# A change to a kernel

A Trainium2 kernel in raw Bass. Each change is traced through the code before it is run; then its result is given, and at the end why.

## The inputs

From the reference program:

~~~python
D_MODEL = 1024
BATCH = 1
SEQ = 256
DEPTH = 2
GRID_W = 64
RET_HEADS = 4
RET_DK = 128
RET_DV = 256
NA_HEADS = 16
NA_DH = 64
NA_WIN_ROWS = 8
NA_WIN_COLS = 16
ML_HEADS = 4
ML_DK = 128
ML_DV = 256
ML_CONV_W = 5
CHUNK = 128
D_FF = -(-8 * D_MODEL // (3 * 256)) * 256
ROPE_BASE = 10000.0
EPS = 1e-6
N_BRANCH = 3
RET_QK = RET_HEADS * RET_DK
RET_V = RET_HEADS * RET_DV
NA_W = NA_HEADS * NA_DH
ML_QK = ML_HEADS * ML_DK
ML_V = ML_HEADS * ML_DV
IN_SPLITS = (RET_QK, RET_QK, RET_V, RET_V, NA_W, NA_W, NA_W, ML_QK, ML_QK, ML_V, ML_V, 4 * ML_HEADS, N_BRANCH * D_MODEL)
IN_W = sum(IN_SPLITS)
kernel_name = "hybrid_retention_natten_mlstm_encoder"
_drawn_inputs = setup_inputs
def setup_inputs(seed: int = 0) -> dict:
    key = jax.random.key(seed)
    ks = jax.random.split(key, 24)
    f32 = jnp.float32
    def nrm(k, shape, scale):
        return jax.random.normal(k, shape, f32) * scale
    x = nrm(ks[0], (BATCH, SEQ, D_MODEL), 1.0)
    norm1_g = 1.0 + nrm(ks[1], (DEPTH, D_MODEL), 0.02)
    w_in = nrm(ks[2], (DEPTH, D_MODEL, IN_W), D_MODEL ** -0.5)
    gate_b = nrm(ks[3], (DEPTH, N_BRANCH * D_MODEL), 0.02)
    ret_base = jnp.log(2.0 ** (5.0 + jnp.arange(RET_HEADS, dtype=f32)) - 1.0)
    ret_decay_logit = ret_base[None, None, :] + nrm(ks[4], (DEPTH, 2, RET_HEADS), 0.1)
    na_rpb = nrm(ks[5], (DEPTH, NA_HEADS, 2 * NA_WIN_ROWS - 1, 2 * NA_WIN_COLS - 1), 0.02)
    ml_conv_w = nrm(ks[6], (DEPTH, ML_CONV_W, 2 * ML_QK), ML_CONV_W ** -0.5)
    ml_conv_b = nrm(ks[7], (DEPTH, 2 * ML_QK), 0.02)
    i_bias = nrm(ks[8], (DEPTH, 2, 1, ML_HEADS), 0.1)
    f_bias = jnp.linspace(3.0, 6.0, ML_HEADS, dtype=f32)[None, None, None, :] + nrm(ks[9], (DEPTH, 2, 1, ML_HEADS), 0.1)
    ml_gate_b = jnp.concatenate([i_bias, f_bias], axis=2)
    ml_norm_g = 1.0 + nrm(ks[10], (DEPTH, ML_V), 0.02)
    w_ret_o = nrm(ks[11], (DEPTH, RET_V, D_MODEL), RET_V ** -0.5)
    w_na_o = nrm(ks[12], (DEPTH, NA_W, D_MODEL), NA_W ** -0.5)
    w_ml_o = nrm(ks[13], (DEPTH, ML_V, D_MODEL), ML_V ** -0.5)
    w_out = nrm(ks[14], (DEPTH, D_MODEL, D_MODEL), D_MODEL ** -0.5)
    norm2_g = 1.0 + nrm(ks[15], (DEPTH, D_MODEL), 0.02)
    w_ffn_up = nrm(ks[16], (DEPTH, D_MODEL, 2 * D_FF), D_MODEL ** -0.5)
    w_ffn_down = nrm(ks[17], (DEPTH, D_FF, D_MODEL), D_FF ** -0.5)
    final_g = 1.0 + nrm(ks[18], (D_MODEL,), 0.02)
    return {"x": x, "norm1_g": norm1_g, "w_in": w_in, "gate_b": gate_b, "ret_decay_logit": ret_decay_logit,
            "na_rpb": na_rpb, "ml_conv_w": ml_conv_w, "ml_conv_b": ml_conv_b, "ml_gate_b": ml_gate_b,
            "ml_norm_g": ml_norm_g, "w_ret_o": w_ret_o, "w_na_o": w_na_o, "w_ml_o": w_ml_o, "w_out": w_out,
            "norm2_g": norm2_g, "w_ffn_up": w_ffn_up, "w_ffn_down": w_ffn_down, "final_g": final_g}
def setup_inputs(seed=0):
    import zlib
    import numpy as np
    out = dict(_drawn_inputs(seed))
    spreads = {}
    factors = {'gate_b': 8.0,
     'na_rpb': 35.311,
     'ml_conv_b': 7.303,
     'ml_norm_g': 6.225,
     'norm2_g': 2.674,
     'final_g': 8.469}
    for name, (base, spread) in spreads.items():
        noise = np.random.default_rng([zlib.crc32(name.encode()), seed]).standard_normal(out[name].shape)
        drawn = base * np.exp(spread * noise) if base else spread * noise
        out[name] = __import__('jax').numpy.asarray(drawn.astype(out[name].dtype))
    for name, factor in factors.items():
        out[name] = (out[name] * factor).astype(out[name].dtype)
    return out
~~~

## The kernel

This version passes the check below. Parts that the changes do not touch are left out, as marked.

~~~python
from contextlib import ExitStack
import numpy as np
import concourse.bass as bass
from concourse import mybir
F32 = mybir.dt.float32
F32R = mybir.dt.float32r
ALU = mybir.AluOpType
ACT = mybir.ActivationFunctionType
AX_X = mybir.AxisListType.X
P = 128
T = 256
NT = T // P
D = 1024
KD = D // P
# ... lines 15 to 18 left out
RET_HEADS, NA_HEADS, ML_HEADS = 4, 16, 4
DK, DV, NA_DH = 128, 256, 64
CONV_W = 5
# ... lines 22 to 29 left out
UK = 2
UPG = KD // UK
RAW = 4
SPLIT = 3
IN_GROUPS = ([("nq", NQ), ("nq", NQ + N512), ("nk", NK), ("nk", NK + N512), ("nv", NV), ("nv", NV + N512),
# ... lines 35 to 39 left out
G_ML, G_MV, G_ROT, G_RV, G_MIX, G_MO, G_RG = 6, 8, 10, 12, 14, 20, 22
G_PROJ = len(IN_GROUPS)
BRANCHES = ("na", "ml", "ret")
G_OUT = G_PROJ + 2 * len(BRANCHES)
GROUPS = G_OUT + 2
GATE_OF = {"ret": 0, "na": 1, "ml": 2}
N_UP = FF // 256
UNITS = [("w", g, i) for g in range(GROUPS) for i in range(UPG)]
for c in range(N_UP + 1):
    UNITS += [("up", c, i) for i in range(UPG) if c < N_UP] + [("down", c - 1, i) for i in range(2) if c]
AT = {unit: v for v, unit in enumerate(UNITS)}
def last_of(g):
    return AT[("w", g, UPG - 1)]
# ... lines 53 to 58 stand in the diff
        after.setdefault(2 * slot + 1, []).append(step)
    put(1, "gate")
    put(3, "gate_rows")
    put(7, "gate_turn")
    for h in range(NA_HEADS):
        put(S_NA + h, "na_scores", h)
        after.setdefault(2 * (S_NA + h) + 2, []).append(("na_exp", h))
    for h in range(NA_HEADS):
        put(S_NA + h + 1, "na_prob", h)
        put(S_NA + h + 2, "na_turn", h)
        put(S_NA + h + 3, "na_values", h)
    for h in range(ML_HEADS):
# ... lines 71 to 84 stand in the diff
    for v in after:
# ... lines 86 to 104 stand in the diff
                use(0, what)
            elif what == "gate_turn":
                use(1, "gate_turn")
            elif what == "na_scores":
                use(0, "na_scores", i)
            elif what == "na_turn":
                use(1, "na_turn", i)
            elif what == "na_values" and i % 2 == 0:
                use(2 + i // 2 % 2, "na_values", i // 2)
            elif what == "ml_scores":
                use(0, "ml_scores", i)
                use(1, "ml_rows", i)
            elif what == "ml_values":
                use(2, "ml_values", i, step[2], 0)
                use(3, "ml_values", i, step[2], 1)
            elif what == "ret_scores":
                use(i % 2, "ret_scores", i)
# ... lines 122 to 130 stand in the diff
COL_NORM1, COL_NORM2, COL_ML, COL_CONV_W, COL_CONV_B = 0, 8, 16, 24, 64
COLUMN = {"norm1": COL_NORM1, "norm2": COL_NORM2, "ml": COL_ML}
BUFFER = {"norm1": 0, "na": 1, "ml": 0, "ret": 1, "merged": 0, "norm2": 1}
def trunk(nc, x_in, norm1_g, w_in, gate_b, ret_decay_logit, na_bias, ml_conv_w, ml_conv_b, ml_gate_b,
# ... lines 135 to 137 left out
    with ctx:
        def sb(name, shape, dtype=F32):
            return ctx.enter_context(nc.sbuf_tensor(name, shape, dtype))
        names = []
        def sem(name):
            s = ctx.enter_context(nc.semaphore(name))
            names.append((name, s))
            return s
        raw = sb("raw", [P, RAW, UK, N512])
        w_hi = sb("w_hi", [P, SPLIT, UK, N512], F32R)
        w_lo = sb("w_lo", [P, SPLIT, UK, N512], F32R)
        x = sb("x", [P, NT, D])
        turned_hi = sb("turned_hi", [P, 2, KD, T], F32R)
        turned_lo = sb("turned_lo", [P, 2, KD, T], F32R)
# ... lines 152 to 155 left out
        tok = sb("tok", [P, NT, D])
        region_a = sb("region_a", [P, 6144])
        region_b = sb("region_b", [P, 6144])
        gate_row = sb("gate_row", [P, 2, N512])
        conv_in = sb("conv_in", [P, 8, T + CONV_W - 1])
        conv_out = sb("conv_out", [P, 8, T])
        mv = sb("mv", [P, NT, ML_HEADS, DV + 1])
        rot = sb("rot", [P, NT, 2, RET_HEADS, DK])
        rv = sb("rv", [P, NT, D])
        small = sb("small", [P, 2048])
        wide = sb("wide", [P, NT, N512])
        ident = sb("ident", [P, P])
        cos = sb("cos", [P, NT, DK])
        sin = sb("sin", [P, NT, DK])
        window = sb("window", [P, GRID_W])
        spread = sb("spread", [16, 2, 64])
        cols_all = sb("cols_all", [P, DEPTH * N_COLS])
        cols = sb("cols", [P, N_COLS])
        gate_w_all = sb("gate_w_all", [P, DEPTH * KD * 16])
        gbias_all = sb("gbias_all", [64, DEPTH * 2])
        gbias = sb("gbias", [64, 2])
# ... lines 177 to 183 stand in the diff
        mixg = region_a[:, 0:6144].rearrange("p (n c) -> p n c", n=NT)
        bias = region_b[:, 0:6144].rearrange("p (h j c) -> p h j c", h=NA_HEADS, j=6)
        rgs = region_b[:, 0:2048].rearrange("p (n c) -> p n c", n=NT)
# ... lines 187 to 190 left out
        up_th = wide[:, :, :].rearrange("p s (n c) -> p s n c", n=NT)
        h_ml = conv_in[:, :, :].rearrange("p k c -> p (k c)")[:, 0:2048].rearrange("p (n c) -> p n c", n=NT)
        o_ret = rot[:, :, :, :, :].rearrange("p n a h d -> p n (a h d)")
# ... lines 194 to 198 left out
        up_s = small[:, 0:512].rearrange("p (n c) -> p n c", n=NT)
        up_v = small[:, 512:1536].rearrange("p (s n c) -> p s n c", s=2, n=NT)
        rows = small[0:N_COLS, 0:DEPTH * P].rearrange("p (l c) -> p l c", l=DEPTH)
        gw = tok[0:64, :, :].rearrange("p n c -> p (n c)").rearrange("p (s t) -> p s t", s=8)
        g_i, g_f, g_e, g_l, g_b, g_a, g_m, g_mt = (gw[:, i, :] for i in range(8))
        g_nm, g_one, g_raw = g_e, g_m, g_mt[0:16, :]
        ss, rstd = stat[:, 0:2], stat[:, 2:4]
        lg_raw, lg_e, lg_l = (small[:, 1024 + 16 * i:1040 + 16 * i] for i in range(3))
        na_max = stat[:, 4:8].rearrange("p (s n) -> p s n", s=2)
        na_sum = stat[:, 8:12].rearrange("p (s n) -> p s n", s=2)
        den = stat[:, 12:16].rearrange("p (d n) -> p d n", d=2)
        rden = stat[:, 16:20].rearrange("p (d n) -> p d n", d=2)
        bn = stat[:, 20:68].rearrange("p (g s) -> p g s", g=8)
# ... lines 212 to 217 stand in the diff
        unit_in = [sem(f"unit_in{i}") for i in range(RAW)]
        hi_ok, lo_ok = sem("hi_ok"), sem("lo_ok")
        unit_used = sem("unit_used")
        acc_read = [sem("acc_read0"), sem("acc_read1")]
        filled = [sem(f"filled{b}") for b in range(4)]
        read = [sem(f"read{b}") for b in range(4)]
        turn_hi = sem("turn_hi")
        bias_in, dist_in = sem("bias_in"), sem("dist_in")
        gate_row_in = [sem("gate_row_in0"), sem("gate_row_in1")]
# ... lines 227 to 232 stand in the diff
        g_abs, g_ln, g_rows = sem("g_abs"), sem("g_ln"), sem("g_rows")
        bias_ok = sem("bias_ok")
        na_soft = sem("na_soft")
# ... lines 236 to 242 left out
        y_ok = sem("y_ok")
# ... lines 244 to 246 left out
        branch_sum = sem("branch_sum")
        x_ok = sem("x_ok")
        up_tanh, up_v_ok = sem("up_tanh"), sem("up_v_ok")
# ... lines 250 to 262 left out
            eng.wait_ge(unit_used, v + 1)
        def wait_group(eng, g):
            wait_unit(eng, last_of(g))
        def wait_group_read(eng, g):
            eng.wait_ge(acc_read[g % 2], g // 2 + 1)
        def wait_filled(eng, *name):
            bank, n = USES[name]
            eng.wait_ge(filled[bank], n)
        def wait_read(eng, *name):
            bank, n = USES[name]
            eng.wait_ge(read[bank], n)
        def pair(g):
            return acc[:, 2 * (g % 2):2 * (g % 2) + 2, :]
        def pair_fm(g):
            return pair(g).rearrange("p b (k t) -> p (b k) t", t=T)
        def layer_end(eng, key):
# ... lines 279 to 281 left out
        class Steps:
            def __init__(self, eng, semaphore):
                self.eng, self.semaphore, self.n = eng, semaphore, 0
            def link(self, ins):
                self.n += 1
                ins.then_inc(self.semaphore, 1)
                self.eng.wait_ge(self.semaphore, self.n)
        @block.sync
        def _(sp):
# ... lines 291 to 308 left out
            with sp.Fori(0, DEPTH) as l:
                for v in range(len(UNITS)):
                    slot = v % RAW
# ... lines 312 to 315 left out
                    for i, src in enumerate(parts):
                        sp.dma_start(raw[:, slot, :, width * i:width * (i + 1)], src).then_inc(unit_in[slot], 16)
                sp.wait_ge(arrived, 4)
                for _, s in layer_sems:
                    sp.sem_clear(s)
                for e in go.values():
                    sp.sem_inc(e, 1)
            sp.dma_start(raw[:, 0, :, :], final_g.partition_broadcast(P).rearrange(
                "p (k c) -> p k c", k=2)).then_inc(final_g_in, 16)
            for n in range(NT):
                sp.wait_ge(fin_y, n + 1)
                sp.dma_start(out[0, n * P:(n + 1) * P, :], tok[:, n, :]).then_inc(out_sem, 16)
            sp.wait_ge(out_sem, 16 * NT)
        def unit_in_count(v):
            return sum(32 if UNITS[w][0] == "up" else 16 for w in range(v % RAW, v + 1, RAW))
        @block.tensor
        def _(pe):
            def begin(*name):
                bank, n = USES[name]
# ... lines 335 to 347 stand in the diff
                            ins = pe.transpose(mix[:, b, j * T + n * P:j * T + (n + 1) * P],
                                               src[:, n, c:c + P], ident[:])
                    ins.then_inc(filled[b], 1)
            def products(dst, left_hi, left_lo, right_hi, right_lo, first, last, **kw):
                pe.matmul(dst, left_hi, right_hi, start=first, stop=False, **kw)
                pe.matmul(dst, left_hi, right_lo, start=False, stop=False, **kw)
                return pe.matmul(dst, left_lo, right_hi, start=False, stop=last, **kw)
            def mixer(step):
                what, h = step[0], step[1] if len(step) > 1 else None
                if what == "gate":
                    b = begin("gate")
                    pe.wait_ge(gate_lo_ok, 1)
                    for k in range(KD):
                        ins = products(mix[0:16, b, 0:T], gate_hi[:, k, :], gate_lo[:, k, :],
                                       turned_hi[:, 0, k, :], turned_lo[:, 0, k, :], k == 0, k == KD - 1)
# ... lines 363 to 441 left out
                elif what == "ret_scores":
                    b = begin("ret_scores", h)
                    if h == 0:
                        for i in range(4):
                            wait_read(pe, "turn", "rot", i)
# ... lines 447 to 462 left out
                elif what == "turn":
                    if h == "rot":
# ... lines 465 to 473 stand in the diff
                    for j in range(2):
                        for n in range(NT):
                            ins = pe.transpose(mix[:, b, j * T + n * P:j * T + (n + 1) * P],
                                               up_v[:, h % 2, n, j * P:(j + 1) * P], ident[:])
                    ins.then_inc(filled[b], 1)
            def left_of(g):
                if g < G_PROJ:
                    return "norm1"
                return BRANCHES[(g - G_PROJ) // 2] if g < G_OUT else "merged"
# ... lines 483 to 486 left out
                                   ident[0:N_COLS, 0:N_COLS])
            ins.then_inc(pre_turn, 1)
# ... lines 489 to 495 stand in the diff
                    hi, lo = w_hi[:, slot, :, :], w_lo[:, slot, :, :]
                    if kind == "w":
# ... lines 498 to 504 left out
                        else:
                            wait_read(pe, "turn", name, i)
                        for k in range(UK):
                            kk = UK * i + k
                            if g >= G_PROJ or IN_GROUPS[g][0] not in FEATURE_MAJOR:
                                for n in range(NT):
                                    c = slice(n * P, (n + 1) * P)
                                    ins = products(pair(g)[:, n, :], turned_hi[:, buf, kk, c],
                                                   turned_lo[:, buf, kk, c], hi[:, k, :], lo[:, k, :],
                                                   kk == 0, kk == KD - 1)
                            else:
                                for j in range(4):
                                    c = slice(j * P, (j + 1) * P)
                                    ins = products(pair_fm(g)[:, j, :], hi[:, k, c], lo[:, k, c],
                                                   turned_hi[:, buf, kk, :], turned_lo[:, buf, kk, :],
                                                   kk == 0 and j % 2 == 0, kk == KD - 1,
                                                   skip_group_check=True)
                    elif kind == "up":
                        if i == 0:
                            for n in range(NT):
                                begin("up", g, n)
                        wait_read(pe, "turn", "norm2", i)
                        for k in range(UK):
# ... lines 528 to 534 stand in the diff
                            wait_group_read(pe, GROUPS - 2)
                            wait_group_read(pe, GROUPS - 1)
                        wait_read(pe, "up_turn", g)
                        for n in range(NT):
                            c = slice(n * P, (n + 1) * P)
                            for j in range(2):
                                ins = products(acc[:, 2 * n + j, :], up_hi[:, g % 2, i, c], up_lo[:, g % 2, i, c],
# ... lines 542 to 544 left out
                    for step in MIXER.get(v, []):
                        mixer(step)
                layer_end(pe, "pe")
        @block.scalar
        def _(act):
            steps = Steps(act, act_step)
            split_to = [0]
            def split(end):
                while split_to[0] < min(end, len(UNITS)):
                    v = split_to[0]
                    act.wait_ge(unit_in[v % RAW], unit_in_count(v))
                    if v >= SPLIT:
# ... lines 557 to 564 stand in the diff
                        act.activation(rot_T[:, 2 * b:2 * b + 2, :], src, ACT.Copy).then_inc(read[b], 1)
                        continue
                    dst = turned_hi[:, BUFFER[name], 2 * b:2 * b + 2, :]
                    if name in COLUMN:
                        if b == 0 and name == "norm1":
                            act.wait_ge(cols_ok, 1)
                        for j in range(2):
                            c = COLUMN[name] + 2 * b + j
                            ins = act.activation(dst[:, j, :], src[:, j, :], ACT.Copy, scale=cols[:, c:c + 1])
                    else:
                        ins = act.activation(dst, src, ACT.Copy, scale=0.5 if name == "merged" else 1.0)
                    ins.then_inc(turn_hi, 1)
            def squares(x_count):
                for n in range(NT):
                    if x_count:
                        act.wait_ge(x_ok, x_count)
                    junk = (wide_flat, small[:, 0:D])[n]
                    act.activation(junk, x[:, n, :], ACT.Square, accum_out=ss[:, n:n + 1]).then_inc(sumsq, 1)
            def group(g):
# ... lines 584 to 604 left out
                elif part == "mo":
# ... lines 606 to 608 left out
                    else:
                        act.wait_ge(y_ok, 1)
                    act.activation(wide[:], pair(g), ACT.Tanh, scale=0.5).then_inc(acc_read[g % 2], 1)
                elif part == "rg":
                    wait_group(act, g)
                    if g == G_RG:
                        act.wait_ge(y_ok, 2)
                    else:
                        wait_group_read(act, g - 1)
                    act.activation(wide[:], pair(g), ACT.Tanh, scale=0.5).then_inc(rg_th, 1)
                elif part == "mix":
# ... lines 620 to 625 left out
                    act.activation(part, part, ACT.Tanh, scale=0.5).then_inc(mix_th, 1)
            def mixer(step):
                what, h = step[0], step[1] if len(step) > 1 else None
                if what == "gate":
                    wait_filled(act, "gate")
                    b = USES[("gate",)][0]
                    act.activation(g_raw, mix[0:16, b, 0:T], ACT.Copy).then_inc(read[b], 1)
# ... lines 633 to 636 left out
                elif what == "gate_turn":
# ... lines 638 to 640 left out
                    act.activation(emt[:], mix[:, b, 2 * 64:4 * 64].rearrange("p (n r) -> p n r", n=NT),
                                   ACT.Exp, scale=-1.0).then_inc(read[b], 1)
# ... lines 643 to 648 left out
                elif what == "na_turn":
                    wait_filled(act, "na_turn", h)
                    b = USES[("na_turn", h)][0]
                    act.activation(na_pT[:, h % 2, :, :], mix[:, b, :].rearrange("p (k c) -> p k c", k=NT),
                                   ACT.Copy).then_inc(read[b], 1)
                elif what == "na_values" and h % 2:
                    p = h // 2
                    wait_filled(act, "na_values", p)
                    act.activation(turned_hi[:, 1, p, :], mix[:, USES[("na_values", p)][0], 0:T],
                                   ACT.Copy).then_inc(turn_hi, 1)
                elif what == "ml_scores":
                    wait_filled(act, "ml_rows", h)
                    b = USES[("ml_rows", h)][0]
# ... lines 662 to 669 left out
                    ins.then_inc(read[b], 1)
                elif what == "ret_values":
                    wait_filled(act, "ret_values", h)
                    b = USES[("ret_values", h)][0]
# ... lines 674 to 682 stand in the diff
                    if h >= 2:
                        wait_unit(act, AT[("down", h - 2, 1)])
                    act.activation(up_hi[:, h % 2, :, :], mix[:, b, :].rearrange("p (k t) -> p k t", k=2),
                                   ACT.Copy).then_inc(turn_hi, 1)
            act.dma_start(ident[:], c_ident).then_inc(consts_in, 16)
            for i, src in enumerate((norm1_g, norm2_g, ml_norm_g)):
                for l in range(DEPTH):
                    act.dma_start(rows[8 * i:8 * i + 8, l, :], src[l].rearrange("(k c) -> k c", c=P)
# ... lines 691 to 711 left out
            act.activation(lg_e, lg_e, ACT.Exp, scale=-1.0).then_inc(pre_ln, 1)
# ... lines 713 to 716 left out
            with act.Fori(0, DEPTH) as l:
                layer[0] = l
                squares(0)
# ... lines 720 to 726 stand in the diff
                    if v == 3:
                        act.dma_start(region_b[:], na_bias[bass.ds(l, 1)].rearrange("a p c -> (a p) c")
                                      ).then_inc(bias_in, 16)
# ... lines 730 to 732 left out
                    if kind == "w" and i == UPG - 1 and g < G_PROJ:
                        group(g)
                    if kind == "up" and i == UPG - 1:
# ... lines 736 to 745 stand in the diff
                        act.activation(wide_flat, conv_out[:, 4 * j:4 * j + 4, :].rearrange("p k t -> p (k t)"),
                                       ACT.Tanh, scale=0.5).then_inc(conv_th, 1)
                    if slot == 26:
                        act.wait_ge(rot_ok, 4)
                        act.dma_start(wide[:], c_dist).then_inc(dist_in, 16)
                    if slot == 32:
                        act.wait_ge(decay_arg, RET_HEADS)
                        act.activation(decay, decay, ACT.Exp).then_inc(decay_ok, 1)
                    for step in MIXER.get(v, []):
                        mixer(step)
                layer_end(act, "act")
            for n in range(NT):
                act.activation(small[:, n * D:(n + 1) * D], x[:, n, :], ACT.Square,
                               accum_out=ss[:, n:n + 1]).then_inc(fin_sq, 1)
        @block.gpsimd
        def _(pool):
            steps = Steps(pool, pool_step)
            def rsqrt(dst, src, scale):
                steps.link(pool.tensor_scalar(dst, src, scale, EPS, ALU.mult, ALU.add))
                return pool.tensor_tensor(dst, dst, half[:, 0:dst.shape[-1]], ALU.pow)
            pool.memset(half, -0.5).then_inc(fixed_ok, 1)
            pool.memset(gbias_all[:], 0.0).then_inc(fixed_ok, 1)
            pool.memset(mv[:, :, :, DV:DV + 1], 1.0).then_inc(fixed_ok, 1)
            pool.memset(stat[:, 0:4], 0.0).then_inc(fixed_ok, 1)
            pool.wait_ge(fixed_ok, 4)
            pool.wait_ge(consts_in, 16 * 5)
            with pool.Fori(0, DEPTH):
# ... lines 773 to 775 left out
                rsqrt(rstd, ss, 1.0 / D).then_inc(rstd_ok, 1)
# ... lines 777 to 786 left out
                        pool.affine_select(block_, block_, pattern=[[s, P]], compare_op=ALU.is_ge, fill=0.0,
                                           base=0, channel_multiplier=-s).then_inc(ml_mask, 1)
                for i in range(2):
# ... lines 790 to 796 stand in the diff
            pool.wait_ge(fin_step, 1)
            pool.tensor_tensor(rstd, rstd, half[:, 0:NT], ALU.pow).then_inc(fin_rs, 1)
        @block.vector
        def _(dve):
            steps = Steps(dve, dve_step)
            link = steps.link
# ... lines 803 to 808 left out
                                      w_hi[:, v % SPLIT, :, :].bitcast(F32), ALU.subtract).then_inc(lo_ok, 1)
                    split_to[0] += 1
            def low_part(dst, src, scale, hi):
# ... lines 812 to 819 stand in the diff
                    if name in COLUMN:
                        c = COLUMN[name] + 2 * b
                        low_part(lo[:, 0, :], src[:, 0, :], cols[:, c:c + 1], hi[:, 0, :])
                        ins = dve.scalar_tensor_tensor(lo[:, 1, :], src[:, 1, :], cols[:, c + 1:c + 2],
                                                       hi[:, 1, :].bitcast(F32), ALU.mult, ALU.subtract)
# ... lines 825 to 832 stand in the diff
                b = USES[("gate_rows",)][0]
                wait_filled(dve, "gate_rows")
                link(dve.tensor_scalar(g_f, mix[0:64, b, T:2 * T], gbias[:, 1:2], None, ALU.add))
                dve.tensor_scalar(g_i, mix[0:64, b, 0:T], gbias[:, 0:1], None, ALU.add).then_inc(read[b], 1)
                dve.scalar_tensor_tensor(g_e, g_f, -1.0, g_f, ALU.mult, ALU.max).then_inc(g_abs, 1)
                link(dve.memset(g_one, 1.0))
                dve.wait_ge(g_ln, 1)
                link(dve.scalar_tensor_tensor(g_f, g_f, 0.0, g_l, ALU.min, ALU.subtract))
                for r, way in ((slice(0, 32), 1), (slice(32, 64), -1)):
                    link(dve.tensor_tensor_scan(g_b[r, ::way], g_f[r, ::way], g_one[r, :], 0.0, ALU.add, ALU.mult))
                link(dve.tensor_tensor(g_a, g_i, g_b, ALU.subtract))
                for r, way in ((slice(0, 32), 1), (slice(32, 64), -1)):
                    link(dve.tensor_tensor_scan(g_m[r, ::way], g_a[r, ::way], g_a[r, ::way], LOWEST,
                                                ALU.max, ALU.max))
                link(dve.tensor_scalar(g_nm, g_m, -1.0, None, ALU.mult))
                dve.tensor_tensor(g_mt, g_b, g_m, ALU.add).then_inc(g_rows, 1)
            def na_scores(h):
                b = USES[("na_scores", h)][0]
# ... lines 851 to 860 left out
                ins.then_inc(read[b], 1)
# ... lines 862 to 872 left out
            def conv(i, taps):
                if i % 4 == 0 and taps[0] == 0:
                    wait_group_read(dve, G_ML + i // 4)
                for w in taps:
                    if w:
                        dve.wait_ge(conv_tap, 5 * i + 2 * w)
                    for k in (i, i + 1):
                        c = COL_CONV_W + 8 * w + k
                        out_, in_, tap = conv_out[:, k, :], conv_in[:, k, w:w + T], cols[:, c:c + 1]
                        if w == 0:
                            ins = dve.tensor_scalar(out_, in_, tap, cols[:, COL_CONV_B + k:COL_CONV_B + k + 1],
                                                    ALU.mult, ALU.add)
                        else:
                            ins = dve.scalar_tensor_tensor(out_, in_, tap, out_, ALU.mult, ALU.add)
                        ins.then_inc(conv_tap, 1)
            def silu(i):
                dve.wait_ge(conv_th, i + 1)
                part = conv_out[:, 4 * i:4 * i + 4, :].rearrange("p k t -> p (k t)")
                dve.scalar_tensor_tensor(part, wide_flat, 1.0, part, ALU.add, ALU.mult).then_inc(conv_silu, 1)
            def rotary(g, n):
                i = g - G_ROT
                wait_group(dve, g)
                if (i, n) == (0, 0):
                    dve.wait_ge(conv_silu, 2)
                src = pair(g)[:, n, :].rearrange("p (h d) -> p h d", d=DK)
                by = [w[:, n, :].rearrange("p (a d) -> p a d", a=1).to_broadcast([P, RET_HEADS, DK])
                      for w in (cos, sin)]
                xc, xs = (wide[:, j, :].rearrange("p (h d) -> p h d", d=DK) for j in range(2))
                dve.tensor_tensor(xc, src, by[0], ALU.mult)
                ins = dve.tensor_tensor(xs, src, by[1], ALU.mult)
                if n == NT - 1:
                    ins.then_inc(acc_read[g % 2], 1)
                    wait_group_read(dve, g)
                else:
                    link(ins)
                dst = rot[:, n, i, :, :]
                dve.tensor_tensor(dst[:, :, 0:64], xc[:, :, 0:64], xs[:, :, 64:128], ALU.subtract)
                dve.tensor_tensor(dst[:, :, 64:128], xc[:, :, 64:128], xs[:, :, 0:64], ALU.add).then_inc(rot_ok, 1)
                dve.wait_ge(rot_ok, 2 * i + n + 1)
            def decay_exponents(h):
# ... lines 913 to 916 left out
                dve.scalar_tensor_tensor(decay[:, h, :, :], dist[:, 0, :, :], lg[:, h:h + 1], decay[:, h, :, :],
                                         ALU.mult, ALU.add).then_inc(decay_arg, 1)
            def ml_weights(h):
# ... lines 920 to 928 left out
                dve.sem_inc(read[b], 1)
            def ml_out(h, d):
# ... lines 931 to 937 left out
                for n in range(NT):
# ... lines 939 to 945 left out
                    ins.then_inc(read[b], 1)
# ... lines 947 to 962 left out
            def group(g):
                part = IN_GROUPS[g][0]
                c = slice((g % 2) * N512, (g % 2 + 1) * N512)
                if part == "rg":
                    dve.wait_ge(rg_th, g - G_RG + 1)
                    dve.scalar_tensor_tensor(rgs[:, :, c], wide[:], 1.0, pair(g), ALU.add,
                                             ALU.mult).then_inc(acc_read[g % 2], 1)
                elif part == "mo":
                    wait_group_read(dve, g)
                    dve.scalar_tensor_tensor(h_ml[:, :, c], wide[:], 1.0, h_ml[:, :, c], ALU.add,
                                             ALU.mult).then_inc(y_ok, 1)
# ... lines 974 to 980 left out
            def project(g):
# ... lines 982 to 987 left out
                dve.scalar_tensor_tensor(total if i == 0 else wide[:], mixg[:, :, c0:c0 + N512], 1.0, pair(g),
                                         ALU.add, ALU.mult).then_inc(acc_read[g % 2], 1)
                wait_group_read(dve, g)
                if i:
                    dve.tensor_tensor(total, total, wide[:], ALU.add).then_inc(branch_sum, 1)
                    dve.wait_ge(branch_sum, g - G_PROJ + 1)
                else:
                    dve.sem_inc(branch_sum, 1)
            def mixer(step):
# ... lines 997 to 1003 left out
                elif what == "na_values" and i % 2:
                    p = i // 2
                    b = USES[("na_values", p)][0]
                    low_part(turned_lo[:, 1, p, :], mix[:, b, 0:T], 1.0, turned_hi[:, 1, p, :]).then_inc(read[b], 1)
                elif what == "ml_scores":
                    ml_weights(i)
                elif what == "ml_values":
                    ml_out(i, step[2])
                elif what == "ret_scores":
                    b = USES[("ret_scores", i)][0]
# ... lines 1014 to 1016 left out
                    dve.scalar_tensor_tensor(ret_p[:, i % 2, :, :], mix[:, b, :].rearrange("p (j t) -> p j t", j=NT),
                                             QK_SCALE, decay[:, i, :, :], ALU.mult, ALU.mult).then_inc(ret_wt, 1)
# ... lines 1019 to 1027 stand in the diff
                             up_hi[:, i % 2, :, :]).then_inc(read[b], 1)
            dve.wait_ge(params_in, 16 * 17)
            dve.wait_ge(fixed_ok, 4)
            dve.scalar_tensor_tensor(lg_e, lg_raw, -1.0, lg_raw, ALU.mult, ALU.max).then_inc(pre_abs, 1)
# ... lines 1032 to 1034 left out
            for l in range(DEPTH):
                part = cols_all[:, l * N_COLS + COL_ML:l * N_COLS + COL_ML + 8]
                dve.tensor_scalar(part, part, 0.5, None, ALU.mult).then_inc(pre_cols, 1)
# ... lines 1038 to 1041 left out
            dve.wait_ge(consts_in, 16 * 5)
            dve.wait_ge(x_in_sem, 16)
            with dve.Fori(0, DEPTH) as l:
# ... lines 1045 to 1056 stand in the diff
                    if kind == "w" and i == UPG - 1:
                        if g < G_PROJ:
                            group(g)
                        elif g < G_OUT:
                            project(g)
                        else:
# ... lines 1063 to 1065 left out
                            wait_group_read(dve, g)
                            dve.sem_inc(x_ok, 1)
                    if kind == "up" and i == UPG - 1:
# ... lines 1069 to 1087 stand in the diff
                        mixer(step)
                    if slot == S_ML + 2 * ML_HEADS:
                        for n in range(NT):
                            wait_read(dve, "ml_values", ML_HEADS - 1, 1, n)
                        head_stats(h_ml)
                    if slot == S_ML + 2 * ML_HEADS + 1:
                        head_norm(0, h_ml)
                    if slot == S_RET + 1 + RET_HEADS:
                        for h in range(RET_HEADS):
                            wait_read(dve, "ret_values", h)
                        head_stats(o_ret)
                    if slot == S_RET + 2 + RET_HEADS:
                        head_norm(1, o_ret)
                    if v == last_of(G_RG + 1):
                        wait_group_read(dve, G_RG)
                        wait_group_read(dve, G_RG + 1)
                        dve.scalar_tensor_tensor(o_ret, o_ret, 0.5, rgs, ALU.mult, ALU.mult).then_inc(y_ok, 1)
# ... lines 1105 to 1111 left out
            for n in range(NT):
                dve.scalar_tensor_tensor(tok[:, n, :], x[:, n, :], rstd[:, n:n + 1],
                                         raw[:, 0, :, :].rearrange("p k c -> p (k c)"), ALU.mult,
                                         ALU.mult).then_inc(fin_y, 1)
def shape_constants():
    ident = np.eye(P, dtype=np.float32)
    half = DK // 2
# ... lines 1119 to 1143 left out
def kernel(**inputs):
# ... lines 1145 to 1151 left out
    for name, a in laid_out.items():
        arrays[f"in_{name}"] = a
        args.append(nc.dram_tensor(f"in_{name}", a.shape, mybir.dt.from_np(a.dtype), kind="ExternalInput").ap())
    args.append(nc.dram_tensor("out_0", (1, T, D), F32, kind="ExternalOutput").ap())
# ... lines 1156 to 1158 left out
~~~

## The check

Each version is built for the chip and then run in the instruction-level simulator with its race detector on. The run must end, and the outputs must be finite and agree with the reference within bounds. A version can fail by a data race, a semaphore race, a deadlock, NaN or inf, wrong values, a read of memory that it has not written, or a refusal by the build. The simulator fills memory that was never written with NaN and refuses most reads of bytes that still belong to an earlier tile.

## Change 1, to the kernel above

~~~diff
--- before.py
+++ after.py
@@ -53,6 +53,9 @@
 S_NA = 2 * 6
 S_ML = S_NA + NA_HEADS + 3
 S_RET = S_ML + 9
+V_CONV = 4 * G_ML + 4
+V_SILU = (V_CONV + 9, V_CONV + 16)
+V_ROTARY = (V_CONV + 17, V_CONV + 18, V_CONV + 20, V_CONV + 22)
 def mixer_schedule():
     after = {}
     def put(slot, *step):
@@ -71,14 +74,17 @@
         put(S_ML + 2 * h, "ml_scores", h)
         put(S_ML + 2 * h + 1, "ml_values", h, 0)
         put(S_ML + 2 * h + 2, "ml_values", h, 1)
-    put(S_RET, "turn", "rot")
+    put(S_RET, "turn", "rot", 0)
+    put(S_RET, "turn", "rot", 1)
     for h in range(RET_HEADS):
         put(S_RET + 1 + h, "ret_scores", h)
         put(S_RET + 2 + h, "ret_values", h)
-    put(2 * G_PROJ + 1, "turn", "ml")
-    put(2 * G_PROJ + 4, "turn", "ret")
-    put(2 * G_OUT - 1, "turn", "merged")
-    put(2 * GROUPS - 1, "turn", "norm2")
+    for half in range(2):
+        put(2 * G_PROJ + 1, "turn", "ml", half)
+        put(2 * G_PROJ + 4, "turn", "ret", half)
+    for name, g, v in (("merged", G_OUT, AT[("w", G_OUT, 0)]), ("norm2", GROUPS, AT[("up", 0, 0)])):
+        after.setdefault(last_of(g - 2) + 2, []).append(("turn", name, 0))
+        after.setdefault(v, []).append(("turn", name, 1))
     for c in range(N_UP):
         v = AT[("up", c + 1, 0)] if c < N_UP - 1 else AT[("down", c - 1, 1)]
         after.setdefault(v, []).append(("up_turn", c))
@@ -86,19 +92,22 @@
         after[v].sort(key=lambda s: s[0] in ("na_scores", "ml_scores", "ret_scores"))
     return after
 MIXER = mixer_schedule()
+def up_banks(c):
+    return (0, 1) if c % 2 == 0 else (2, 3)
 def bank_uses():
     count, uses = [0] * 4, {}
     def use(bank, *name):
         count[bank] += 1
         uses[name] = (bank, count[bank])
-    def turn(name):
-        for b in range(4):
+    def turn(name, half):
+        for b in (2 * half, 2 * half + 1):
             use(b, "turn", name, b)
-    turn("norm1")
+    turn("norm1", 0)
+    turn("norm1", 1)
     for v, (kind, c, k) in enumerate(UNITS):
         if kind == "up" and k == 0:
-            use(0, "up", c, 0)
-            use(1, "up", c, 1)
+            for n in range(NT):
+                use(up_banks(c)[n], "up", c, n)
         for step in MIXER.get(v, []):
             what, i = step[0], step[1] if len(step) > 1 else None
             if what in ("gate", "gate_rows"):
@@ -122,9 +131,9 @@
             elif what == "ret_values":
                 use(2 + i % 2, "ret_values", i)
             elif what == "turn":
-                turn(i)
+                turn(i, step[2])
             elif what == "up_turn":
-                use(2 + i % 2, "up_turn", i)
+                use(up_banks(i)[0], "up_turn", i)
     return uses
 USES = bank_uses()
 N_COLS = 72
@@ -177,7 +186,7 @@
         lg_all = sb("lg_all", [P, DEPTH * 8])
         acol = sb("acol", [P, NT, 64])
         emt = sb("emt", [P, NT, 64])
-        stat = sb("stat", [P, 108])
+        stat = sb("stat", [P, 112])
         nqT = region_a[:, 0:2048].rearrange("p (k t) -> p k t", k=8)
         nkT = region_a[:, 2048:4096].rearrange("p (k t) -> p k t", k=8)
         nv = region_a[:, 4096:6144].rearrange("p (n c) -> p n c", n=NT)
@@ -212,6 +221,7 @@
         mean_var = stat[:, 68:84].rearrange("p (g s) -> p g s", g=8)
         rs8 = stat[:, 84:92]
         lg = stat[:, 100:108]
+        half_rstd, half_rstd2 = stat[:, 108:110], stat[:, 110:112]
         half = stat[:, 92:100]
         acc = ctx.enter_context(nc.psum_tensor("acc", [P, 4, N512], F32))
         mix = ctx.enter_context(nc.psum_tensor("mix", [P, 4, N512], F32))
@@ -227,6 +237,7 @@
         cols_ok = sem("cols_ok")
         sumsq = sem("sumsq")
         rstd_ok = sem("rstd_ok")
+        half_rstd_ok = sem("half_rstd_ok")
         xs_ok = sem("xs_ok")
         gate_hi_ok, gate_lo_ok = sem("gate_hi_ok"), sem("gate_lo_ok")
         decay_arg, decay_ok = sem("decay_arg"), sem("decay_ok")
@@ -335,13 +346,15 @@
                 if n > 1:
                     pe.wait_ge(read[bank], n - 1)
                 return bank
-            def turn(name, src):
-                for b in range(4):
+            def turn(name, src, half):
+                for b in (2 * half, 2 * half + 1):
                     begin("turn", name, b)
                     if name == "merged":
-                        pe.wait_ge(branch_sum, 5 + b // 2)
+                        pe.wait_ge(branch_sum, 5 + half)
+                    if name == "norm2":
+                        pe.wait_ge(x_ok, 1 + half)
                     if name == "ml":
-                        pe.wait_ge(y_ok, 1 + b // 2)
+                        pe.wait_ge(y_ok, 1 + half)
                     for j in range(2):
                         for n in range(NT):
                             c = (2 * b + j) * P
@@ -465,9 +478,7 @@
                         pe.wait_ge(rot_ok, 4)
                     elif h == "ret":
                         pe.wait_ge(y_ok, 3)
-                    elif h == "norm2":
-                        pe.wait_ge(xs_ok, 4)
-                    turn(h, {"rot": o_ret, "ml": h_ml, "ret": o_ret, "merged": tok, "norm2": tok}[h])
+                    turn(h, {"rot": o_ret, "ml": h_ml, "ret": o_ret, "merged": tok, "norm2": x}[h], step[2])
                 elif what == "up_turn":
                     b = begin("up_turn", h)
                     pe.wait_ge(up_v_ok, h + 1)
@@ -489,7 +500,8 @@
             pe.wait_ge(pre_cols, 1)
             with pe.Fori(0, DEPTH):
                 pe.wait_ge(xs_ok, 2)
-                turn("norm1", tok)
+                turn("norm1", tok, 0)
+                turn("norm1", tok, 1)
                 for v, (kind, g, i) in enumerate(UNITS):
                     slot = v % SPLIT
                     pe.wait_ge(lo_ok, v + 1)
@@ -528,7 +540,7 @@
                             kk = UK * i + k
                             for n in range(NT):
                                 c = slice(n * P, (n + 1) * P)
-                                ins = products(mix[:, n, :], turned_hi[:, 1, kk, c], turned_lo[:, 1, kk, c],
+                                ins = products(mix[:, up_banks(g)[n], :], turned_hi[:, 1, kk, c], turned_lo[:, 1, kk, c],
                                                hi[:, k, :], lo[:, k, :], kk == 0, kk == KD - 1)
                     else:
                         if (g, i) == (0, 0):
@@ -557,8 +569,8 @@
                         wait_unit(act, v - SPLIT)
                     act.activation(w_hi[:, v % SPLIT, :, :], raw[:, v % RAW, :, :], ACT.Copy).then_inc(hi_ok, 1)
                     split_to[0] += 1
-            def turned_banks(name):
-                for b in range(4):
+            def turned_banks(name, half):
+                for b in (2 * half, 2 * half + 1):
                     wait_filled(act, "turn", name, b)
                     src = mix[:, b, :].rearrange("p (k t) -> p k t", k=2)
                     if name == "rot":
@@ -674,9 +686,9 @@
                     act.activation(o_ret[:, :, h * DV:(h + 1) * DV], mix[:, b, :].rearrange(
                         "p (n c) -> p n c", n=NT), ACT.Copy).then_inc(read[b], 1)
                 elif what == "turn":
-                    if h == "norm2":
+                    turned_banks(h, step[2])
+                    if (h, step[2]) == ("norm2", 1):
                         squares(2)
-                    turned_banks(h)
                 elif what == "up_turn":
                     wait_filled(act, "up_turn", h)
                     b = USES[("up_turn", h)][0]
@@ -720,7 +732,8 @@
                 act.activation(gate_hi[:], gate_w_all[:, bass.ds(l * (KD * 16), KD * 16)].rearrange(
                     "p (k c) -> p k c", k=KD), ACT.Copy).then_inc(gate_hi_ok, 1)
                 split(2)
-                turned_banks("norm1")
+                turned_banks("norm1", 0)
+                turned_banks("norm1", 1)
                 for v, (kind, g, i) in enumerate(UNITS):
                     split(v + 3)
                     slot = (v - 1) // 2 if v % 2 else None
@@ -736,10 +749,14 @@
                         wait_unit(act, v)
                         if g >= 2:
                             act.wait_ge(up_v_ok, g - 1)
-                        act.activation(up_th[:, g % 2, :, :], mix[:, 0:2, 0:256], ACT.Tanh,
-                                       scale=0.5).then_inc(up_tanh, 1)
-                    if slot in (18, 22):
-                        j = (slot - 18) // 4
+                        if g == 0:
+                            act.wait_ge(half_rstd_ok, 2)
+                        for n in range(NT):
+                            ins = act.activation(up_th[:, g % 2, n, :], mix[:, up_banks(g)[n], 0:256], ACT.Tanh,
+                                                 scale=half_rstd[:, n:n + 1])
+                        ins.then_inc(up_tanh, 1)
+                    if v + 1 in V_SILU:
+                        j = V_SILU.index(v + 1)
                         act.wait_ge(conv_tap, 4 * CONV_W * (j + 1))
                         if j:
                             act.wait_ge(conv_silu, 1)
@@ -790,7 +807,10 @@
                     pool.wait_ge(bn_ok, i + 1)
                     rsqrt(rs8, mean_var[:, :, 1], 1.0).then_inc(rs_ok, 1)
                 pool.wait_ge(sumsq, 4)
-                rsqrt(rstd, ss, 1.0 / D).then_inc(rstd_ok, 1)
+                steps.link(rsqrt(rstd, ss, 1.0 / D))
+                pool.tensor_scalar(half_rstd, rstd, 0.5, None, ALU.mult).then_inc(half_rstd_ok, 1)
+                pool.wait_ge(half_rstd_ok, 1)
+                pool.tensor_tensor(half_rstd2, half_rstd, rstd, ALU.mult).then_inc(half_rstd_ok, 1)
                 layer_end(pool, "pool")
             pool.wait_ge(fin_sq, 2)
             pool.tensor_scalar(rstd, ss, 1.0 / D, EPS, ALU.mult, ALU.add).then_inc(fin_step, 1)
@@ -812,8 +832,8 @@
                 turned[0] += 1
                 dve.wait_ge(turn_hi, turned[0])
                 return dve.scalar_tensor_tensor(dst, src, scale, hi.bitcast(F32), ALU.mult, ALU.subtract)
-            def turned_banks(name):
-                for b in range(4):
+            def turned_banks(name, half):
+                for b in (2 * half, 2 * half + 1):
                     src = mix[:, b, :].rearrange("p (k t) -> p k t", k=2)
                     k = slice(2 * b, 2 * b + 2)
                     lo, hi = turned_lo[:, BUFFER[name], k, :], turned_hi[:, BUFFER[name], k, :]
@@ -825,8 +845,8 @@
                     else:
                         ins = low_part(lo, src, 0.5 if name == "merged" else 1.0, hi)
                     ins.then_inc(read[b], 1)
-            def scale_x(count):
-                dve.wait_ge(rstd_ok, count)
+            def scale_x():
+                dve.wait_ge(rstd_ok, 1)
                 for n in range(NT):
                     dve.tensor_scalar(tok[:, n, :], x[:, n, :], rstd[:, n:n + 1], None, ALU.mult).then_inc(xs_ok, 1)
             def gates():
@@ -1019,9 +1039,7 @@
                     dve.wait_ge(ret_wt, i + 1)
                     dve.sem_inc(read[b], 1)
                 elif what == "turn" and i != "rot":
-                    if i == "norm2":
-                        scale_x(2)
-                    turned_banks(i)
+                    turned_banks(i, step[2])
                 elif what == "up_turn":
                     b = USES[("up_turn", i)][0]
                     low_part(up_lo[:, i % 2, :, :], mix[:, b, :].rearrange("p (k t) -> p k t", k=2), 1.0,
@@ -1045,12 +1063,13 @@
                 dve.tensor_copy(cols[:], cols_all[:, bass.ds(l * N_COLS, N_COLS)]).then_inc(cols_ok, 1)
                 dve.tensor_copy(gbias[:], gbias_all[:, bass.ds(l * 2, 2)])
                 link(dve.tensor_copy(lg, lg_all[:, bass.ds(l * 8, 8)]))
-                scale_x(1)
+                scale_x()
                 dve.wait_ge(gate_hi_ok, 1)
                 dve.tensor_tensor(gate_lo[:], gate_w_all[:, bass.ds(l * (KD * 16), KD * 16)].rearrange(
                     "p (k c) -> p k c", k=KD), gate_hi[:].bitcast(F32), ALU.subtract).then_inc(gate_lo_ok, 1)
                 split(2)
-                turned_banks("norm1")
+                turned_banks("norm1", 0)
+                turned_banks("norm1", 1)
                 for v, (kind, g, i) in enumerate(UNITS):
                     split(v + 3)
                     slot = (v - 1) // 2 if v % 2 else -1
@@ -1069,19 +1088,26 @@
                         dve.wait_ge(up_tanh, g + 1)
                         if g >= 2:
                             wait_filled(dve, "up_turn", g - 2)
-                        link(dve.scalar_tensor_tensor(up_s, up_th[:, g % 2, :, :], 1.0, mix[:, 0:2, 0:256],
+                        if g == 0:
+                            dve.wait_ge(half_rstd_ok, 2)
+                        a, b = up_banks(g)
+                        link(dve.scalar_tensor_tensor(up_s, up_th[:, g % 2, :, :], 1.0, mix[:, a:b + 1, 0:256],
                                                       ALU.add, ALU.mult))
-                        dve.scalar_tensor_tensor(up_v[:, g % 2, :, :], up_s, 0.5, mix[:, 0:2, 256:512],
-                                                 ALU.mult, ALU.mult).then_inc(up_v_ok, 1)
+                        for n in range(NT):
+                            ins = dve.scalar_tensor_tensor(up_v[:, g % 2, n, :], up_s[:, n, :], half_rstd2[:, n:n + 1],
+                                                           mix[:, a + n, 256:512], ALU.mult, ALU.mult)
+                        ins.then_inc(up_v_ok, 1)
                         dve.wait_ge(up_v_ok, g + 1)
-                        dve.sem_inc(read[0], 1)
-                        dve.sem_inc(read[1], 1)
-                    if 14 <= slot < 22:
-                        conv((slot - 14) // 2 * 2, (range(3), range(3, CONV_W))[slot % 2])
-                    if slot in (18, 22):
-                        silu((slot - 18) // 4)
-                    if 22 <= slot < 26:
-                        rotary(G_ROT + (slot - 22) // 2, slot % 2)
+                        dve.sem_inc(read[a], 1)
+                        dve.sem_inc(read[b], 1)
+                    if V_CONV <= v < V_CONV + 16 and v % 2 == 0:
+                        j = (v - V_CONV) // 2
+                        conv(j // 2 * 2, (range(3), range(3, CONV_W))[j % 2])
+                    if v in V_SILU:
+                        silu(V_SILU.index(v))
+                    if v in V_ROTARY:
+                        j = V_ROTARY.index(v)
+                        rotary(G_ROT + j // 2, j % 2)
                     if 28 <= slot < 32:
                         decay_exponents(slot - 28)
                     for step in MIXER.get(v, []):
~~~

### Trace

1. Hunks in order.
 - Constants `V_CONV` = 4*6+4 = 28, `V_SILU` = (37, 44), `V_ROTARY` = (45, 46, 48, 50).
 - `mixer_schedule`: turns split in halves; "merged" and "norm2" halves placed by unit.
 - `up_banks`: even c uses mix banks 0,1; odd c uses 2,3. `up_turn` takes the first of the pair.
 - `stat` grows from 108 to 112 columns; `half_rstd` is 108:110, `half_rstd2` 110:112; semaphore `half_rstd_ok` is added.
 - PE turn: norm2 waits `x_ok` and transposes `x`; up matmuls write the new banks.
 - ACT: `squares(2)` moves after the second norm2 half; per-n Tanh with a scale column; the silu Tanh moves to `v + 1 in V_SILU`.
 - Pool: second rsqrt, then two products. DVE: `scale_x` only once; gated up product with `half_rstd2`; conv, silu and rotary by v.

2. Unit numbering. UPG = 4, so w unit (g,i) is v = 4g+i. Slot s is v = 2s+1, and `put(slot)` keys 2*slot+1. G_PROJ is 24 if the groups run G_RG = 22, 23. G_OUT = 30, GROUPS = 32. The w units end at v = 127, and ("up",0,0) is v = 128. Merged half 0: last_of(28)+2 = 115+2 = 117; half 1: AT(w,30,0) = 120. Norm2 half 0: last_of(30)+2 = 125; half 1: 128. The old keys were 2*59+1 = 119 and 2*63+1 = 127.

3. Does PE meet turned data before it is produced? On PE, v's matmuls precede `MIXER.get(v)`. Merged half 1 is issued after unit 120's matmuls (g = 30, i = 0), which need `wait_read(pe, "turn", "merged", 0)`, bank 0, half 0, issued at 117. Unit 121 needs bank 1, half 0; unit 122 needs bank 2, from 120. Norm2: unit 128 (up, i = 0) needs bank 0, from 125; 129 bank 1; 130 bank 2, from 128. Closed in PE order.

4. Do merged's waits resolve? Half 0 waits `branch_sum` >= 5, half 1 >= 6. `project(g)` increments once per group: g = 28 gives 5, at v = 115; g = 29 gives 6, at v = 119. On DVE, merged half 0 at 117 follows 115, and half 1 at 120 follows 119. ACT has only the turn. With g = 28, g % 2 = 0: is total column half 0 complete then? The old code waited `5 + b // 2`, the same pairing. The buffer is 0, last held by norm1 or ml. `left_of` for 28, 29 is "ret", BUFFER 1, and "ml" sits at g = 26, 27, finished at unit 111. ACT's write to `turned_hi` buffer 0 at 117 follows PE's transpose, issued after unit 111; PE matmuls complete in program order, and the transpose's increment covers them. Closed.

5. Norm2 writes buffer 1, last read by ret units 112–119. PE transposes at 125, after those, so `filled` orders it. The transpose reads `x`: half 0 waits `x_ok` 1, half 1 waits 2. DVE adds x for g = 30 at v = 123 and g = 31 at 127; `x_ok` gets one per group after `wait_group_read`. Half 0 covers b = 0,1, c = 2b+j to 3, columns 0..511, the first output group. Closed, given that group 30 is columns 0:512. DVE order at 125: turn half 0, needing PE's turn at 125, which needs DVE 123. At 128: DVE after 127. No cycle.

6. Does bank sharing order the norm2 half-1 turn with up 0? USES at v = 128: the "up" uses precede the MIXER. PE at 128 does begin("up",0,n) on banks 0,1, then matmuls, then turn half 1 on banks 2,3. up(0) on bank 0 waits for the previous use, "turn norm2 0", to be read by DVE; ACT's read of that bank precedes DVE's via `turn_hi`. Up 0 reads are increments by DVE at v = 131. Matches.

7. Up pipeline. Units: c = 0: 128–131; c = 1: up 132–135, down(0) 136,137; c = 2: up 138–141, down(1) 142,143. up_turn 0 at AT(up,1,0) = 132, up_turn 1 at 138. up_turn(0) on bank 0, after up 0. up 1 begins at 132 on banks 2,3, whose prior uses are the norm2 turns 2,3. up 2 at 138 on bank 0 waits up_turn 0's read, done by DVE at 132. At 138, up 2 is listed, then up_turn 1 on bank 2. up 3 at 144 on bank 2 waits up_turn 1. PE at 132: matmuls then up_turn 0 waits `up_v_ok` 1, incremented at DVE 131, needing PE unit 131. Bank 0's `read` is incremented by DVE only after `up_v_ok`, so begin passes. Last: c = N_UP-1 lands at AT("down", N_UP-2, 1), after up N_UP-1; down(N_UP-1) needs `wait_read("up_turn")` next. Closed.

8. Does the group-wide `first` on up matmuls collide across banks? Each of banks a, b holds its own accumulation; i = 0, k = 0 starts each bank, N = 512 columns. A PSUM bank conflict: ACT Tanh reads both banks at 131, DVE reads after `up_tanh`. Tanh n = 0 and n = 1 on ACT; only the last increments. ACT is strict FIFO, yet completion of the first needs a claim: DVE reads th from n = 0 too. The kernel's norm1 turn already increments only after the second of two `act.activation` calls (`ins.then_inc(turn_hi, 1)`), and that passes, though this alone is the detector's tolerance rather than a hardware statement; in-order FIFO per engine supports it. Likewise DVE's `ins.then_inc(up_v_ok, 1)` over two products.

9. Math. h = rstd·m, with norm2 columns applied at the turn. Half 1: silu(u)·g, u = rstd·a: tanh(0.5·rstd·a) = Tanh scale `half_rstd`. up_s = (th+1)·a; times `half_rstd2` = 0.5·rstd², times b. Equals 0.5·(1+th)·rstd a·rstd b. Row scale commutes with the product. Tokens are on partitions, n selects the column; matches `rstd[:, n]`.

10. Does the half_rstd chain deadlock? ACT's `squares(2)` at 128 waits `x_ok` 2, fires `sumsq` to 4; Pool waits 4, then rsqrt. ACT at 131 (g = 0) waits `half_rstd_ok` 2; DVE too. `Steps.link` on Pool waits pool_step; n counts per instruction. rsqrt uses one link inside and one more outside; `steps.n` is Python-time and the loop body traces once. Whether pool_step is cleared per layer lies in `layer_sems`, left out; rsqrt already used that chain inside the loop. `half_rstd_ok` is made through `sem`, and its position falls among the loop semaphores near `rstd_ok`, so the clear should cover it; the slicing line is left out.

11. Does Pool's rstd overwrite race with readers? `scale_x` read rstd at layer start; Pool waits `sumsq` 4 much later. On the next layer Pool writes rstd after layer_end; ACT and DVE readers of half_rstd finish before layer_end. Previously `rstd_ok` reached 2; now 1, waited as 1. `fin`: `pool.tensor_scalar(rstd, ...)` after `fin_sq`. Closed. `half` at 92:100 is unaffected.

12. `squares(2)` junk is `wide_flat` and `small[:, 0:D]`. Now it runs after turned half 1 at v = 128. `wide` aliases `up_th`, first written by ACT at 131, same engine. `small` holds `up_s` (0:512) and `up_v` (512:1536), written by DVE at 131 after `half_rstd_ok` 2, which follows `sumsq` 4. Before, the order came from rstd_ok through the norm2 turn. `wide`'s earlier DVE users are the project steps (through `branch_sum`) and end before `x_ok`. Step 8's ACT write of `up_th` after the junk write is same engine, WAW, and ACT's own `half_rstd_ok` wait for 2 closes it.

13. `tok` no longer is written by scale_x at norm2. The `merged` turn reads tok; the next layer's `scale_x` writes it after layer_end. gw lives in tok early. Final `fin_y` writes tok. Closed.

14. Conv schedule. Old: slots 14–21, v = 29..43 odd, silu at v = 37 and 45, rotary at 45, 47, 49, 51. New conv: v = 28, 30, ..., 42; silu 37, 44; rotary 45, 46, 48, 50. conv(0) at v = 28 waits `wait_group_read(dve, 6)`, group 6 at v = 27, by ACT presumably. conv(4) at j = 4, v = 36 waits group 7's read, at v = 31. silu(0) at 37 needs conv i = 0,2: taps done by v = 34. ACT at v = 36 waits `conv_tap` 20: 5*4 = 20 after j = 0..3. DVE also issues j = 4 at 36, raising conv_tap past 20; >= is met already by ordering? Counts: j = 0..3 give 20 increments; DVE in order.

15. Is `conv_tap` >= 20 met by other increments? conv(4, taps 0–2) increments on the same DVE queue, in order, so 20 requires the earlier ones. Old slot 18 had conv before silu the same way. `dve.wait_ge(conv_tap, 5*i+2*w)`: i = 4, w = 1: 22, fine.

16. silu(1) at 44 needs ACT Tanh at v = 43: `conv_tap` 40, last conv at v = 42. ACT waits `conv_silu` 1, DVE at 37. On ACT at v = 43, order: the group step for g = 10 (last unit 43) comes before it; rot groups are DVE's. Wide conflict: silu(1) reads `wide_flat`; rotary waits `conv_silu` 2. Rotary group 10 at 45, 46: `wait_group` 10, v = 43. rotary(11) at 48, 50: last_of(11) = 47. PE group 12 (v = 48) needs pair 0 read: acc_read at DVE 46. PE at 52 needs group 11's, DVE 50. Closed.

17. Does wide carry between rotary calls? Rotary n = 0 writes wide after prior reads via `rot_ok` wait. ACT slot 26 (v = 53) waits `rot_ok` 4, done at 50. Splits between: DVE at v = 44 does split(47), needing PE only to unit 43; ACT likewise. group(9), mv, v = 39 unaffected. ACT's Tanh at 36 uses wide; the old time was 37.

18. Turn rot: both halves at S_RET (31+9 = 40, v = 81). Two list entries. The sort is stable with key False for turns. PE half 0: waits; then half 1. ACT handles 4 banks in order. Ml at 49 (v = 99), half 1 `y_ok` 2; ret at 52. DVE skips "rot"; ACT increments read.

19. Stat tail: `stat[:, 0:4]` memset only; columns 108:112 are written by Pool before reads. Scale operands are [P,1] fp32 in SBUF. `tensor_tensor` on Pool of two SBUF inputs is legal. Growth is 16 bytes per partition.

20. Weighing. Every bank count, semaphore count and order examined agrees. The riskiest access is ACT and DVE reading `half_rstd`/`half_rstd2` and reusing `small`; `wait_ge(half_rstd_ok, 2)` on both closes it. Remaining doubt rests on left-out lines, such as the x-add and the layer clear list. The forecast is a pass.

Verdict before the run: it passes the check (chance of passing: 75 in 100).

### Result

The version deadlocked.

~~~text
DeadlockException: Deadlock detected!
simulate(): machine quiescent with 13 timeline(s) still parked — deadlock:
  Core 0: DVE waits for ACT, ACT waits for PE, PE waits for DVE.
  The program has branches, so an instruction said to be still to come may never run.
  Core 0: DVE is stuck at I-7100 (TensorScalarPtr, kernel.py:834): turn_hi (Sem117) is 28 and must be >= 29. ACT I-5109 (Activation, kernel.py:585) adds 1 on each pass of its loop, and ACT is stuck in that loop at I-5807; 38 more instructions would add to it.
  Core 0: ACT is stuck at I-5807 (Activation, kernel.py:697): filled0 (Sem109) is 31 and must be >= 32. PE I-1432 (Matmult, kernel.py:361) adds 1 on each pass of its loop, and PE is stuck in that loop at I-4147; 35 
~~~

## Trying a fix

ACT waits in `up_turn` 0 for filled0 >= 32, and DVE waits for the turn_hi increment that ACT would then make, its 29th. Bank 0 has 30 uses up to the norm2 turn: norm1, gate, gate_rows, 16 na_scores, 4 ml_scores, rot, 2 ret_scores, ml, ret, merged and norm2. `use` then counts "up" 0 as 31 and `up_turn` 0 as 32. No printed line adds to `filled` for an "up" use, so the transpose brings it only to 31. PE likely stops at unit 135 for `lo_ok`. The message is cut before PE's wait. The line that set it off is `use(up_banks(i)[0], "up_turn", i)`: the turns formerly had banks 2 and 3 without "up" uses. The repair must supply one fill per "up" use on both banks. DVE can give it before the `read` increments, which order the next use.

~~~diff
--- before.py
+++ after.py
@@ -1099,4 +1099,6 @@
                         ins.then_inc(up_v_ok, 1)
                         dve.wait_ge(up_v_ok, g + 1)
+                        dve.sem_inc(filled[a], 1)
+                        dve.sem_inc(filled[b], 1)
                         dve.sem_inc(read[a], 1)
                         dve.sem_inc(read[b], 1)
~~~

Each `up_turn` wait now finds its full count on banks 0 and 2. The new increments follow every earlier fill and its readers, and PE starts the next use only after the `read` increments behind them, so none can release a wait early. `filled` now has increments from two engines, as `read` already has. The main risk is a second fault in the later up units or the next layer, which this deadlock hid. Chance of passing: 83 in 100.

The patched version passed the check.

The pass confirms the missing `filled` count; no chip run was made. The patch cures it: `begin` already waited for the `read` increments behind, so no overlap is given up. "must supply one fill per "up" use on both banks" is false: `sem_inc(filled[b], 1)` feeds no later wait in the layer, and `wait_filled` could instead take a target without "up" uses. PE's stop at unit 135 fits the printed `split(v + 3)` and `pe.wait_ge(lo_ok, v + 1)`, but part of DVE's `split` is left out and the message is cut before PE's wait.

## Why change 1 failed

The deciding rule comes from the code: a wait must count the increments really made. One number in `USES` serves two semaphores, `read` and `filled`, and an `up` use raised only the first. Before the change, no use of banks 0 and 1 that followed `up` in the layer waited on `filled`. A chip would hang too: the Trainium skill's page on debugging hangs lists unsatisfiable semaphore waits as a cause (not run).

The trace in hindsight. Step 7 went wrong. It tested `begin` and the `read` counts, said "Bank 0's `read` is incremented by DVE only after `up_v_ok`, so begin passes" and ended "Closed" without putting numbers into `wait_filled(act, "up_turn", h)`. It took a use number that was right for `read` as right for `filled` as well. Step 20's "Every bank count, semaphore count and order examined agrees" therefore did not cover that count, and its "Remaining doubt rests on left-out lines" was wrong: the fault could be seen in printed lines.

The check that was missing is short. For each `up` use, find the line that raises each semaphore: `dve.sem_inc(read[a], 1)` stands for `read`, and nothing printed stands for `filled`. The patched version adds just that increment. The trace named no fault at all.

To carry over. When a change moves a use onto a PSUM bank shared with another kind of use, recount every semaphore that takes its target from the shared use number, checking for each wait that its target equals the increments really made by then. A use that does not increment must either be left out of that target or be given an increment.
